# A change to a kernel

A Trainium2 kernel in raw Bass. Each change is traced through the code before it is run; then its result is given, and at the end why.

## The inputs

From the reference program:

~~~python
D_MODEL = 1024
BATCH = 1
SEQ = 512
DEPTH = 1
D_G = D_MODEL // 4
N_GROUPS = 5
D_MIX = N_GROUPS * D_G
N_SUB = 4
HEAD_DIM = D_G // N_SUB
CONV_A = 3
CONV_D = 31
CHUNK = 128
POOL_WINDOWS = (2, 4, 8, 16)
MEM_LEN = 256
LN_EPS = 1e-5
DEEPNORM_ALPHA = (2.0 * DEPTH) ** 0.25
DEEPNORM_BETA = (8.0 * DEPTH) ** -0.25
SPLIT_SIZES = (D_G, D_G, D_G, D_G, D_G, D_G, D_G, D_G, D_G, D_MIX)
D_IN = sum(SPLIT_SIZES)
SPLIT_OFFSETS = tuple(int(o) for o in np.cumsum(SPLIT_SIZES)[:-1])
DEPTH_2 = 2
N_MIXERS = 2
N_MLSTM = (DEPTH_2 + 1) // 2
N_HGRN = DEPTH_2 // 2
CHUNK_2 = 64
M_HEADS = 8
M_DV = D_MODEL // M_HEADS
M_DQK = M_DV // 2
M_QK = M_HEADS * M_DQK
M_V = M_HEADS * M_DV
M_PROJ = 2 * M_QK + 2 * M_V + 2 * M_HEADS
CONV_K = 4
IGATE_CAP = 15.0
HG_EXPAND = 128
HG_HEADS = D_MODEL // HG_EXPAND
HG_DK = HG_EXPAND
HG_DV = D_MODEL // HG_HEADS
HG_PROJ = 2 * HG_HEADS * HG_DK + 2 * D_MODEL
D_FF = 2816
N_EXPERTS = 8
TOP_K = 2
D_FF_EXPERT = D_FF // 2
EPS = 1e-6
NEG = -1e30
def setup_inputs(seed=0):
    out = dict(first_inputs(seed))
    for name, value in second_inputs(seed + 1).items():
        if name != "x":
            out[name + "_2"] = value
    return out
def setup_inputs(seed=0):
    import zlib
    import numpy as np
    out = dict(_drawn_inputs(seed))
    spreads = {}
    factors = {'mem': 3.363,
     'sg_ln_g': 8.0,
     'sg_ln_b': 8.0,
     'sg_b': 4.582,
     'pool_scale': 3.612,
     'cc_dw_b': 8.0,
     'cc_ln_g': 6.406,
     'cc_ln_b': 6.761,
     'w_kv': 3.581,
     'norm1_w_2': 5.624,
     'norm2_w_2': 3.582,
     'final_norm_w_2': 8.894,
     'm_i_bias_2': 8.0,
     'm_conv_b_2': 55.938,
     'm_norm_w_2': 8.0,
     'h_norm_w_2': 8.0}
    for name, (base, spread) in spreads.items():
        noise = np.random.default_rng([zlib.crc32(name.encode()), seed]).standard_normal(out[name].shape)
        drawn = base * np.exp(spread * noise) if base else spread * noise
        out[name] = __import__('jax').numpy.asarray(drawn.astype(out[name].dtype))
    for name, factor in factors.items():
        out[name] = (out[name] * factor).astype(out[name].dtype)
    return out
~~~

## The kernel

This version passes the check below. Parts that the changes do not touch are left out, as marked.

~~~python
from contextlib import ExitStack
import concourse.bass as bass
from concourse import mybir
F32 = mybir.dt.float32
U32 = mybir.dt.uint32
ALU = mybir.AluOpType
ACT = mybir.ActivationFunctionType
AX = mybir.AxisListType.X
P = 128
S = 512
ST = S // P
D = 1024
KD = D // P
# ... lines 14 to 16 left out
HEADS = 8
FF = 2816
FFE = FF // 2
KF = FF // P
KE = FFE // P
EXPERTS = 8
ALPHA = 2.0 ** 0.25
SLOTS = 8
SLOT = 11 * P
BANKS = 4
BIG = 1e30
# ... lines 28 to 36 stand in the diff
          ("lb", 8), ("h_norm", 8), ("mi_b", 1), ("mf_b", 1)]
CONSTS = [("ident", P), ("tri", P), ("neg", P), ("restart", S), ("pinv", 32), ("pwin", 2), ("eps5", 1),
          ("eps6", 1), ("iota", EXPERTS), ("one", 1), ("before", P), ("first_row", EXPERTS), ("tok_id", ST)]
STREAM = [("kv", 4, KD), ("in", 28, KD), ("out", 8, 10), ("m_in", 24, KD), ("m_out", 8, KD),
          ("ffn_up", 2 * KF, KD), ("ffn_down", 16, KE), ("h_in", 32, KD), ("h_out", 8, KD)]
def columns(table):
    at, out = 0, {}
    for name, n in table:
        out[name] = (at, at + n)
        at += n
    return out, at
PCOL, NPAR = columns(PARAMS)
CCOL, NCST = columns(CONSTS)
class Link:
    def __init__(self, sem):
        self.sem, self.n = sem, 0
    def on(self, eng):
        def step(ins):
            self.n += 1
            ins.then_inc(self.sem, 1)
            eng.wait_ge(self.sem, self.n)
            return ins
        return step
class Stream:
    def __init__(self):
        self.uses, self.last, self.done = [0] * SLOTS, [0] * SLOTS, 0
    def place(self, n, kt, dram):
        plan = Plan()
        plan.n, plan.kt, plan.dram = n, kt, dram
        plan.done = self.done
        plan.uses = list(self.uses)
# ... lines 68 to 75 left out
def rows(i, n):
    return slice(i * n, (i + 1) * n)
class Chip:
    def __init__(self, nc, ctx):
        self.nc, self.ctx = nc, ctx
        sb = self.sb
        self.X = sb("x_res", [P, KD, S])
        self.HN = sb("x_norm", [P, KD, S])
        self.A = sb("act", [P, 32, S])
        self.W = sb("work", [P, 18, S])
        self.ring = sb("ring", [P, SLOTS, SLOT])
# ... lines 87 to 89 left out
        self.ones256 = sb("ones256", [P, P])
        self.ones1024 = sb("ones1024", [P, P])
        self.ones = sb("ones", [P, P])
        self.lvl = sb("lvl", [P, 8, P], U32)
        self.sel = sb("sel", [HEADS, HEADS, P])
        self.sgw = sb("sgw", [P, 4, P])
        self.sgb = sb("sgb", [P, 2, P])
        self.plw = sb("plw", [P, 2, P])
        self.pw = sb("pw", [P, 2, DG])
        self.gw = sb("gw", [P, KD, 16])
        self.rw = sb("rw", [P, KD, EXPERTS])
# ... lines 101 to 108 stand in the diff
        self.d_rows = dram("normed_rows", (S, D))
        self.d_result = dram("expert_rows", (PASSES * ROWS, D))
        self.ps = ctx.enter_context(nc.psum_tensor("banks", [P, 8, S], F32))
        self.loaded = [self.sem(f"slot{s}_loaded") for s in range(SLOTS)]
        self.blocks_done = self.sem("blocks_done")
        self.evac = self.sem("blocks_out")
        self.vlink, self.alink, self.glink, self.plink = (Link(self.sem(n)) for n in
                                                          ("dve_step", "act_step", "pool_step", "pe_step"))
        self.norm_in, self.norm_mean, self.norm_cent, self.norm_sq, self.norm_var, self.norm_std = (
            self.sem(n) for n in ("norm_in", "norm_mean", "norm_centred", "norm_squared", "norm_var", "norm_std"))
        self.norms = self.means = self.waited = 0
        self.stored = self.sem("stored")
    def sb(self, name, shape, dt=F32):
        return self.ctx.enter_context(self.nc.sbuf_tensor("sb_" + name, shape, dt))
    def sem(self, name):
        return self.ctx.enter_context(self.nc.semaphore(name))
# ... lines 125 to 127 left out
    def c(self, name):
        a, b = CCOL[name]
        return self.cst[:, a:b]
def load_first(m, sp, plan):
    w = plan.kt * P
    for s in range(min(SLOTS, plan.n)):
        if plan.free[s]:
            sp.wait_ge(m.blocks_done, plan.free[s])
        sp.dma_start(m.ring[:, s, 0:w], plan.dram[s]).then_inc(m.loaded[s], 16)
def load_rest(m, sp, plan):
    w = plan.kt * P
    def load(b, s):
        sp.wait_ge(m.blocks_done, b + (plan.done + 1 - SLOTS))
        sp.dma_start(m.ring[:, s, 0:w], plan.dram[b]).then_inc(m.loaded[s], 16)
# ... lines 142 to 148 left out
def product(m, pe, plan, block, loop=True, after=None):
    def one(b, s, use):
        pe.wait_ge(m.loaded[s], use * 16 + 16 * (plan.uses[s] + 1))
        out = b + (plan.done + 1 - BANKS)
        if not isinstance(out, int) or out > 0:
            pe.wait_ge(m.evac, out)
        block(m.ps[:, s % BANKS, :], m.ring[:, s, :]).then_inc(m.blocks_done, 1)
# ... lines 156 to 179 left out
class Norm:
    def __init__(self, m, v, ones, sq, std, eps, centred, waits=True, bank=4):
# ... lines 182 to 185 left out
        self.v, self.ones, self.sq, self.std, self.eps, self.bank = v, ones, sq, std, eps, bank
        self.n = v.shape[1]
    def pe(self, m, pe):
        bank, nt = m.ps[:, self.bank, :], self.n
# ... lines 190 to 196 left out
        bank = m.ps[:, self.bank + 1, :]
# ... lines 198 to 209 left out
    def root(self, m, act):
        act.wait_ge(m.norm_var, self.k)
        m.nc.scalar.activation(self.std, m.ps[:, self.bank + 1, :], ACT.Sqrt, bias=self.eps).then_inc(m.norm_std, 1)
    def dve(self, m, dve):
        if self.mean_k:
            dve.wait_ge(m.norm_mean, self.mean_k)
            mean = m.ps[:, self.bank, :].unsqueeze(1).broadcast_to([P, self.n, S])
            m.nc.vector.tensor_tensor(self.v, self.v, mean, ALU.subtract).then_inc(m.norm_cent, 1)
# ... lines 218 to 221 left out
def give(eng, ins, sem, count):
    ins.then_inc(sem, 1)
    eng.wait_ge(sem, count)
DA, DGT, XC, XA, BA, CA, V, U, Q, GATE = 0, 2, 4, 6, 8, 10, 12, 14, 16, 18
YA, YB, YC, YD, YE = 0, 2, 4, 6, 8
def stage_setup(m, a):
    nc = m.nc
    m.s_small, m.s_x, m.s_mem, m.s_gel, m.s_const = (m.sem(n) for n in ("small_loaded", "x_loaded", "mem_loaded",
                                                                        "table_loaded", "consts_set"))
    m.s_zero = m.sem("table_cleared")
    m.memT = m.W[:, 14:18, :].rearrange("p a (b c) -> p (a b) c", c=MEM)
    with nc.Block() as block:
        @block.sync
        def _(sp):
            sp.dma_start(m.memT, a["memT"]).then_inc(m.s_mem, 16)
            load_first(m, sp, m.plans["kv"])
            sp.dma_start(m.X[:], a["xT"]).then_inc(m.s_x, 16)
        @block.scalar
        def _(act):
            for out, src in ((m.par[:], a["par"]), (m.cst[:], a["cst"]), (m.lvl[:], a["lvl"]), (m.sel[:], a["sel"]),
# ... lines 242 to 245 left out
                act.dma_start(out, src).then_inc(m.s_small, 16)
# ... lines 247 to 251 left out
            nc.scalar.activation(m.cond[:], m.p("c"), ACT.Silu).then_inc(m.alink.sem, 1)
            m.alink.n += 1
            act.wait_ge(m.alink.sem, m.alink.n)
        @block.vector
        def _(dve):
            step = m.vlink.on(dve)
            for t, v in ((m.ones128, 1 / P), (m.ones256, 1 / DG), (m.ones1024, 1 / D), (m.ones, 1.0)):
                step(nc.vector.memset(t[:], v))
        @block.gpsimd
        def _(pool):
# ... lines 262 to 267 stand in the diff
def stage_project(m):
    nc, A, W = m.nc, m.A, m.W
    chunk = [W[:, 2 + 2 * i:4 + 2 * i, :].rearrange("p a c -> p (a c)") for i in range(CHUNKS)]
    sums = [m.HN[:, 2 * i:2 * i + 2, :].rearrange("p a c -> p (a c)") for i in range(2)]
    chunk_in, chunk_used = [m.sem(f"cond_loaded{i}") for i in range(CHUNKS)], m.sem("cond_used")
    acc_ready, acc_done = m.sem("cond_summed"), m.sem("cond_out")
    kv, inn, out = m.plans["kv"], m.plans["in"], m.plans["out"]
    m.kT, m.vm = A[:, 28, :].rearrange("p (j c) -> p j c", c=MEM), A[:, 29, :].rearrange("p (t c) -> p t c", c=DG)
    m.conv = W[:, 10:12, :]
    with nc.Block() as block:
        @block.sync
        def _(sp):
            load_first(m, sp, inn)
            load_rest(m, sp, inn)
            load_first(m, sp, out)
        @block.tensor
        def _(pe):
            pe.wait_ge(m.s_mem, 16)
            keys, values = by_features(m, m.memT, KD), by_tokens(m, m.memT, KD, 2)
            turn = iter((keys, keys, values, values))
# ... lines 288 to 306 left out
        def _(act):
            step = m.alink.on(act)
            for b in range(4):
                act.wait_ge(m.blocks_done, kv.done + b + 1)
                if b < 2:
                    nc.scalar.activation(m.kT[:, b, :], m.ps[:, b, 0:MEM], ACT.Copy).then_inc(m.evac, 1)
                else:
                    nc.scalar.activation(m.vm[:, :, rows(b - 2, P)],
                                         m.ps[:, b, 0:2 * P].rearrange("p (t c) -> p t c", c=P),
                                         ACT.Copy).then_inc(m.evac, 1)
            for b in range(inn.n):
                act.wait_ge(m.blocks_done, inn.done + b + 1)
                how = (ACT.Sigmoid if DGT <= b < XC else ACT.Gelu_apprx_tanh if V <= b < Q else
                       ACT.Silu if b >= GATE else ACT.Copy)
                nc.scalar.activation(A[:, b, :], m.ps[:, b % BANKS, :], how).then_inc(m.evac, 1)
        @block.vector
        def _(dve):
            step = m.vlink.on(dve)
            ready = lambda tile: dve.wait_ge(m.evac, inn.done + tile)
            h = A[:, DA:DA + 2, :]
            nch = 2 * 6 * D // COND
            def conditioning(c):
# ... lines 329 to 331 left out
                for k in range(KD):
                    n = c * KD + k
                    dve.wait_ge(chunk_in[n % CHUNKS], 16 * (n // CHUNKS + 1))
                    src, out, w = chunk[n % CHUNKS], sums[c % 2], m.cond[:, k:k + 1]
# ... lines 336 to 388 left out
            for layer in range(2):
                for half, w in ((0, "norm1"), (1, "norm2")):
                    at = layer * 48 + half * 24 + 8
# ... lines 392 to 394 left out
def stage_mix(m):
    nc, A, W, ps = m.nc, m.A, m.W, m.ps
# ... lines 397 to 405 left out
    (vn_ready, vt_ready, vt_out, mixed, mixed_used, conv_ready, conv_act, pw_done, pool_done, score, score_top, probs,
     probs_scaled, pt_ready, pt_out, pv_done, masked, y_out) = (m.sem("mix_" + n) for n in (
# ... lines 408 to 410 left out
    with nc.Block() as block:
# ... lines 412 to 417 left out
        def _(pe):
# ... lines 419 to 443 left out
            for h in range(4):
# ... lines 445 to 455 left out
                        last = nc.tensor.transpose(ps[:, 4 + k, rows(t, P)], prob[:, t, rows(k, P)], m.c("ident"))
                last.then_inc(pt_ready, 1)
                pe.wait_ge(pt_out, h + 1)
                if h == 0:
                    pe.wait_ge(y_out, 1)
# ... lines 461 to 531 left out
    nc, step = m.nc, m.vlink.on(dve)
# ... lines 533 to 536 left out
def stage_out(m):
# ... lines 538 to 540 left out
    with nc.Block() as block:
# ... lines 542 to 550 left out
        def _(dve):
            for b in range(plan.n):
                dve.wait_ge(m.blocks_done, plan.done + b + 1)
                nc.vector.scalar_tensor_tensor(m.X[:, b, :], m.X[:, b, :], ALPHA, m.ps[:, b % BANKS, :], ALU.mult,
                                               ALU.add).then_inc(m.evac, 1)
            dve.wait_ge(m.evac, plan.done + plan.n)
# ... lines 557 to 579 left out
def stage_m_project(m):
    nc, A, W, ps = m.nc, m.A, m.W, m.ps
# ... lines 582 to 585 left out
    gates, gate_in, gate_soft, f_ready, em_in, conv_in, c_ready, cT_ready = (m.sem("m_" + n) for n in (
        "gates", "gate_rows", "gate_funcs", "forget", "floor_in", "conv_in", "decay", "decay_turned"))
    with nc.Block() as block:
# ... lines 589 to 593 left out
        def _(pe):
# ... lines 595 to 600 left out
            turn = iter([parts[0]] * 8 + [parts[1]] * 8 + [parts[0]] * 8)
# ... lines 602 to 608 left out
        def _(act):
# ... lines 610 to 614 left out
            for b in range(plan.n):
                act.wait_ge(m.blocks_done, plan.done + b + 1)
                how = ACT.Sigmoid if b >= 16 else ACT.Copy
                nc.scalar.activation(A[:, b, :], ps[:, b % BANKS, :], how).then_inc(m.evac, 1)
# ... lines 619 to 660 left out
def stage_m_heads(m):
    nc, A, W, ps, g = m.nc, m.A, m.W, m.ps, m.g
# ... lines 663 to 668 left out
    def totals(pe, h):
# ... lines 670 to 672 left out
        for bank in (6, 5):
# ... lines 674 to 676 left out
            last.then_inc(counted if bank == 6 else summed, 1)
# ... lines 678 to 748 left out
def stage_residual(m, name, act_in, kt, gate, nxt, halves=1):
    nc, plan = m.nc, m.plans[name]
    with nc.Block() as block:
# ... lines 752 to 757 left out
        def _(pe):
            parts = [by_features(m, act_in[:, h * kt:(h + 1) * kt, :], kt) for h in range(halves)]
            turn = iter(parts * plan.n)
            product(m, pe, plan, lambda bank, w: next(turn)(bank, w))
        @block.vector
        def _(dve):
            step = m.vlink.on(dve)
            for b in range(plan.n):
                dve.wait_ge(m.blocks_done, plan.done + b + 1)
                x = m.X[:, b // halves, :]
                nc.vector.scalar_tensor_tensor(x, m.ps[:, b % BANKS, :], gate(b // halves), x, ALU.mult,
                                               ALU.add).then_inc(m.evac, 1)
                if halves > 1:
                    dve.wait_ge(m.evac, plan.done + b + 1)
def stage_ffn(m):
    nc, A, W, ps = m.nc, m.A, m.W, m.ps
    plan = m.plans["ffn_up"]
    silu, = (m.sem("ffn_silu"),)
    pairs = SLOTS // 2
    with nc.Block() as block:
# ... lines 778 to 784 left out
        turns, rest = divmod(plan.n // 2, pairs)
        @block.scalar
        def _(act):
            def one(j, s):
                act.wait_ge(m.blocks_done, j * 2 + (plan.done + 1))
                out = j * 2 + (plan.done - 2)
                act.wait_ge(m.evac, out)
                nc.scalar.activation(W[:, s % 2, :], ps[:, 2 * s % BANKS, :], ACT.Silu).then_inc(silu, 1)
# ... lines 793 to 798 left out
        def _(dve):
            def one(j, s):
                dve.wait_ge(silu, j + 1)
                dve.wait_ge(m.blocks_done, j * 2 + (plan.done + 2))
                out = A[:, bass.ds(j, 1), :] if not isinstance(j, int) else A[:, j:j + 1, :]
                nc.vector.tensor_tensor(out, W[:, s % 2:s % 2 + 1, :], ps[:, (2 * s + 1) % BANKS:(2 * s + 1) % BANKS + 1, :],
                                        ALU.mult).then_inc(m.evac, 2)
# ... lines 806 to 814 left out
def stage_h_project(m):
    nc, A, W, ps = m.nc, m.A, m.W, m.ps
    plan = m.plans["h_in"]
    lb, oml, ex = m.small[:, 16:24], m.small[:, 24:32], m.small[:, 32:40]
    lb_in, lb_exp, both, log_in, log_out = (m.sem("h_" + n) for n in ("lb_in", "lb_exp", "sigmoids", "log_in", "logs"))
    with nc.Block() as block:
# ... lines 821 to 825 left out
        def _(pe):
            parts = by_features(m, m.HN, KD), by_tokens(m, m.HN, KD, ST)
            turn = iter([parts[0]] * 16 + [parts[1]] * 8 + [parts[0]] * 8)
            product(m, pe, plan, lambda bank, w: next(turn)(bank, w), loop=False)
        @block.scalar
        def _(act):
# ... lines 832 to 834 left out
            for b in range(plan.n):
                act.wait_ge(m.blocks_done, plan.done + b + 1)
                bank = ps[:, b % BANKS, :]
                if 8 <= b < 16:
                    nc.scalar.activation(W[:, b - 8, :], bank, ACT.Sigmoid, scale=-1.0).then_inc(both, 1)
                    nc.scalar.activation(A[:, b, :], bank, ACT.Sigmoid).then_inc(m.evac, 1)
                else:
                    nc.scalar.activation(A[:, b, :], bank, ACT.Copy if 16 <= b < 24 else ACT.Silu).then_inc(m.evac, 1)
# ... lines 843 to 848 left out
        def _(dve):
# ... lines 850 to 863 left out
            for h in range(HEADS):
                dve.wait_ge(m.evac, plan.done + 8 + h + 1)
# ... lines 866 to 875 left out
def stage_h_heads(m):
    nc, A, W, ps, H = m.nc, m.A, m.W, m.ps, m.HN
    t_ready, e_ready, q_ready, k_ready, level_done, level_out, edge_in, cross_in, cross_done, cross_out, \
        head_done = (m.sem("hh_" + n) for n in (
# ... lines 880 to 883 left out
    eq, ek, q1, k1, k0 = W[:, 14, :], W[:, 15, :], W[:, 16, :], W[:, 17, :], W[:, 8, 0:P]
# ... lines 885 to 1034 left out
                        take_values(h - 1)
            take(HEADS - 1, LEVELS - 1)
            for half in range(2):
                finish(HEADS - 2, half)
            take_values(HEADS - 1)
            for half in range(2):
                finish(HEADS - 1, half)
def stage_route(m):
    nc, A, W, ps = m.nc, m.A, m.W, m.ps
    tok = lambda i: W[:, i, 0:ST * EXPERTS].rearrange("p (t e) -> p t e", e=EXPERTS)
    col = lambda i: m.small[:, rows(i, ST)]
# ... lines 1046 to 1053 stand in the diff
        m.sem("r_" + n) for n in ("logits", "exp_in", "exp", "chosen", "ranks", "tables", "scattered", "row_turned",
                                  "row_out", "row_stored"))
    with nc.Block() as block:
        @block.tensor
        def _(pe):
            for t in range(ST):
                for k in range(KD):
                    last = nc.tensor.matmul(ps[:, 4, rows(t, EXPERTS)], m.HN[:, k, rows(t, P)], m.rw[:, k, :],
                                            start=(k == 0), stop=(k == KD - 1))
            last.then_inc(scored, 1)
# ... lines 1064 to 1073 left out
                    nc.tensor.matmul(ps[:, 5, rows(t, EXPERTS)], m.c("before") if s == t else m.ones[:],
                                     both[:, s, :], start=(s == 0), stop=(s == t))
# ... lines 1076 to 1080 left out
        def _(act):
            for t in range(ST):
# ... lines 1083 to 1085 left out
                act.dma_start(m.d_rows[rows(t, P), :], turned[:, t, :]).then_inc(row_stored, 16)
# ... lines 1087 to 1090 left out
        def _(pool):
            pool.wait_ge(tables, 1)
            for j in range(2):
                for t in range(ST):
                    nc.gpsimd.indirect_dma_start(
                        m.d_tokens, bass.IndirectOffsetOnAxis(ap=m.table[:, j * ST + t:j * ST + t + 1], axis=0),
                        m.table[:, 2 * ST + t:2 * ST + t + 1], None).then_inc(scattered, 16)
            pool.wait_ge(scattered, 16 * 2 * ST)
        @block.vector
        def _(dve):
# ... lines 1101 to 1103 left out
            def best(l, top, one):
                step(nc.vector.tensor_reduce(top, l, AX, ALU.max))
                step(nc.vector.tensor_tensor(eq, l, wide(top), ALU.is_equal))
                step(nc.vector.tensor_tensor(eq, eq, over("iota"), ALU.mult))
                step(nc.vector.tensor_reduce(at, eq, AX, ALU.min))
                step(nc.vector.tensor_tensor(one, over("iota"), wide(at), ALU.is_equal))
            best(logits, top1, one1)
            step(nc.vector.scalar_tensor_tensor(l2, one1, -BIG, logits, ALU.mult, ALU.add))
            best(l2, top2, one2)
            give(dve, nc.vector.tensor_tensor(both, one1, one2, ALU.add), chosen, 1)
            give(dve, nc.vector.tensor_tensor(w2, top2, top1, ALU.subtract), exp_in, 1)
            dve.wait_ge(exp_out, 1)
            step(nc.vector.tensor_scalar(w1, w2, 1.0, None, ALU.add))
            step(nc.vector.reciprocal(w1, w1))
# ... lines 1118 to 1133 stand in the diff
    nc, A, W, ps = m.nc, m.A, m.W, m.ps
    up, down = 2 * KE, KD
    total = up + down
    done = m.stream.done
# ... lines 1138 to 1283 stand in the diff
    gate2 = gate_of(m, 1, 1)
    row = lambda i: A[:, 2 * i:2 * i + 2, :].rearrange("p a c -> p (a c)")
    gathered, mixed, turned = [m.sem(f"c_gathered{t}") for t in range(ST)], m.sem("c_mixed"), m.sem("c_turned")
    with nc.Block() as block:
        @block.gpsimd
        def _(pool):
            def gather(table):
                for t in range(ST):
                    for j in range(2):
                        nc.gpsimd.indirect_dma_start(
# ... lines 1294 to 1304 stand in the diff
            step = m.vlink.on(dve)
            for t in range(ST):
                dve.wait_ge(gathered[t], 32)
                a1, a2 = row(2 * t), row(2 * t + 1)
                step(nc.vector.tensor_scalar(a1, a1, m.w12[:, t:t + 1], None, ALU.mult))
                give(dve, nc.vector.scalar_tensor_tensor(a1, a2, m.w12[:, ST + t:ST + t + 1], a1, ALU.mult, ALU.add),
                     mixed, t + 1)
            dve.wait_ge(turned, 1)
            for k in range(KD):
                step(nc.vector.scalar_tensor_tensor(m.X[:, k, :], ps[:, k, :], gate2(k), m.X[:, k, :], ALU.mult,
                                                    ALU.add))
        @block.tensor
        def _(pe):
# ... lines 1318 to 1320 left out
                    last = nc.tensor.transpose(ps[:, k, rows(t, P)], row(2 * t)[:, rows(k, P)], m.c("ident"))
            last.then_inc(turned, 1)
def stage_final(m, a):
    nc = m.nc
    norm = Norm(m, m.X[:], m.ones1024[:], m.W[:, 0:8, :], m.W[:, 8, :], m.c("eps6"), False, waits=False)
    ready = m.sem("out_ready")
    with nc.Block() as block:
# ... lines 1328 to 1340 left out
        def _(sp):
            for i in range(KD):
                sp.wait_ge(ready, i + 1)
                sp.dma_start(a["out"][:, i, :], m.HN[:, i, :]).then_inc(m.stored, 16)
            sp.wait_ge(m.stored, 16 * KD)
# ... lines 1346 to 1376 left out
def lay_out(np, i):
# ... lines 1378 to 1380 left out
    row = lambda v: np.pad(v.reshape(HEADS, 1), ((0, P - HEADS), (0, 0)))
# ... lines 1382 to 1408 left out
    m_in, up = i["m_w_in_2"][0], 2 * HEADS
    out["gw"] = tiles(m_in[:, -up:])
    order = [12, 13, 14, 15, 10, 11, 0, 1, 2, 3, 4, 5, 8, 9, 6, 7, 16, 17] + list(range(18, 28))
# ... lines 1412 to 1419 left out
    pair = lambda g, u: np.stack([weight_blocks(np, g), weight_blocks(np, u)], 1).reshape(-1, P, D)
    out["w_ffn_up"] = pair(i["ffn_w_gate_2"][0], i["ffn_w_up_2"][0])
    down = i["ffn_w_down_2"][0].reshape(2, KE, P, KD, P).transpose(3, 0, 2, 1, 4)
# ... lines 1423 to 1426 left out
def kernel(**inputs):
# ... lines 1428 to 1437 left out
    got = r.results[0]["out"]
    return np.ascontiguousarray(got.transpose(2, 1, 0)).reshape(1, S, D)
~~~

## The check

Each version is built for the chip and then run in the instruction-level simulator with its race detector on. The run must end, and the outputs must be finite and agree with the reference within bounds. A version can fail by a data race, a semaphore race, a deadlock, NaN or inf, wrong values, a read of memory that it has not written, or a refusal by the build. The simulator fills memory that was never written with NaN and refuses most reads of bytes that still belong to an earlier tile.

## Change 1, to the kernel above

~~~diff
--- before.py
+++ after.py
@@ -28,9 +28,11 @@
 COND = 1024
 CHUNKS = 4
 CAP = 192
-PASSES = -(-S // CAP)
-TAIL = CAP - P
-ROWS = EXPERTS * CAP
+CAPS = (CAP, 192, 160, 160, 144, 128, 128, 128)
+FIRST = tuple(sum(CAPS[:r]) for r in range(EXPERTS))
+GATHERS = -(-sum(CAPS) // P)
+ROWS = GATHERS * P
+PASSES = max(-(-min(S, 2 * S // max(r + 1, 2)) // CAPS[r]) for r in range(EXPERTS))
 PARAMS = [("conv_a", TAPS_A * 2), ("sg_g", 2), ("sg_b", 2), ("pool_s", 2), ("dw_w", TAPS_D * 2), ("dw_b", 2),
           ("cc_g", 2), ("cc_b", 2), ("ln_g", 8), ("ln_b", 8), ("c", 8), ("ada_b", 96), ("norm1", 16),
           ("norm2", 16), ("final", 8), ("m_conv_w", TAPS_M * 8), ("m_conv_b", 8), ("m_norm", 8),
@@ -101,8 +103,10 @@
         self.mod = sb("mod", [P, 96])
         self.cond = sb("cond", [P, KD])
         self.small = sb("small", [P, 64])
-        self.table = sb("table", [P, 3 * ST + 2 * EXPERTS + 1], U32)
-        self.zero = sb("zero", [EXPERTS, PASSES * CAP], U32)
+        self.table = sb("table", [P, 3 * ST + GATHERS + 1 + EXPERTS], U32)
+        self.rank_caps = sb("rank_caps", [P, EXPERTS])
+        self.rank_first = sb("rank_first", [P, EXPERTS])
+        self.zero = sb("zero", [EXPERTS, PASSES * ROWS // EXPERTS], U32)
         self.w12 = sb("w12", [P, 2 * ST])
         dram = lambda n, shape, dt=F32: nc.dram_tensor(n, shape, dt, kind="Internal").ap()
         self.d_tokens = dram("tokens_of_expert", (PASSES * ROWS, 1), U32)
@@ -262,6 +266,9 @@
             step = m.glink.on(pool)
             for lo, j in ((0, 64), (64, 0)):
                 step(nc.gpsimd.memset(m.plw[lo:lo + 64, :, j:j + 64], 0.0))
+            for r in range(EXPERTS):
+                step(nc.gpsimd.memset(m.rank_caps[:, r:r + 1], float(CAPS[r])))
+                step(nc.gpsimd.memset(m.rank_first[:, r:r + 1], float(FIRST[r])))
             step(nc.gpsimd.memset(m.zero[:], 0))
             pool.dma_start(m.d_tokens.rearrange("(e r) o -> e (r o)", e=EXPERTS), m.zero[:]).then_inc(m.s_zero, 16)
             pool.wait_ge(m.s_zero, 16)
@@ -1046,8 +1053,15 @@
     wide = lambda c: c.unsqueeze(2).broadcast_to([P, ST, EXPERTS])
     over = lambda n: m.c(n).unsqueeze(1).broadcast_to([P, ST, EXPERTS])
     logits, l2, eq, one1, one2, both, place = (tok(i) for i in range(7))
+    pair = lambda i: W[:, i, 64:64 + EXPERTS * EXPERTS].rearrange("p (e r) -> p e r", r=EXPERTS)
+    greater, is_rank, picked = (pair(i) for i in range(3))
+    key, rank, cap, first, limit, spare = (W[:, 3, 64 + 8 * i:72 + 8 * i] for i in range(6))
+    of_row = lambda t: t.unsqueeze(2).broadcast_to([P, EXPERTS, EXPERTS])
+    of_col = lambda t: t.unsqueeze(1).broadcast_to([P, EXPERTS, EXPERTS])
+    tokens_wide = lambda t: t.unsqueeze(1).broadcast_to([P, ST, EXPERTS])
     top1, top2, at, slot1, slot2 = (col(i) for i in range(5))
     most = m.small[:, 20:21]
+    over_at = 3 * ST + GATHERS
     w1, w2 = m.w12[:, 0:ST], m.w12[:, ST:2 * ST]
     turned = W[:, 8:16, :].rearrange("p (t a) c -> p t (a c)", t=ST)
     scored, exp_in, exp_out, chosen, placed, tables, scattered, row_ready, row_out, row_stored = (
@@ -1118,16 +1132,34 @@
             step(nc.vector.tensor_tensor(w2, w2, w1, ALU.mult))
             dve.wait_ge(placed, 1)
             ranks = ps[:, 5, 0:(ST + 1) * EXPERTS].rearrange("p (t e) -> p t e", e=EXPERTS)
-            step(nc.vector.tensor_tensor(place, ranks[:, 0:ST, :], over("first_row"), ALU.add))
+            counts = ranks[:, ST, :]
+            step(nc.vector.scalar_tensor_tensor(key, counts, float(EXPERTS), m.c("iota"), ALU.mult, ALU.subtract))
+            step(nc.vector.tensor_tensor(greater, of_col(key), of_row(key), ALU.is_gt))
+            step(nc.vector.tensor_reduce(rank, greater, AX, ALU.add))
+            step(nc.vector.tensor_scalar(rank, rank, float(-EXPERTS), None, ALU.add))
+            step(nc.vector.tensor_tensor(is_rank, of_row(rank), of_col(m.c("iota")), ALU.is_equal))
+            step(nc.vector.tensor_tensor(picked, is_rank, of_col(m.rank_caps[:]), ALU.mult))
+            step(nc.vector.tensor_reduce(cap, picked, AX, ALU.add))
+            step(nc.vector.tensor_tensor(picked, is_rank, of_col(m.rank_first[:]), ALU.mult))
+            step(nc.vector.tensor_reduce(first, picked, AX, ALU.add))
+            step(nc.vector.tensor_tensor(place, ranks[:, 0:ST, :], tokens_wide(first), ALU.add))
+            step(nc.vector.tensor_scalar(spare, cap, -1.0, float(ROWS), ALU.mult, ALU.add))
             for n in range(1, PASSES):
-                step(nc.vector.tensor_scalar(eq, ranks[:, 0:ST, :], float(n * CAP), float(ROWS - CAP), ALU.is_ge,
-                                             ALU.mult))
+                step(nc.vector.tensor_scalar(limit, cap, float(n), None, ALU.mult))
+                step(nc.vector.tensor_tensor(eq, ranks[:, 0:ST, :], tokens_wide(limit), ALU.is_ge))
+                step(nc.vector.tensor_tensor(eq, eq, tokens_wide(spare), ALU.mult))
                 step(nc.vector.tensor_tensor(place, place, eq, ALU.add))
             for one, slot in ((one1, slot1), (one2, slot2)):
                 step(nc.vector.tensor_tensor(one, one, place, ALU.mult))
                 step(nc.vector.tensor_reduce(slot, one, AX, ALU.add))
-            step(nc.vector.tensor_reduce(most, ranks[:, ST, :], AX, ALU.max))
-            step(nc.vector.tensor_copy(m.table[:, 3 * ST + 2 * EXPERTS:], most))
+            step(nc.vector.tensor_tensor(cap, counts, cap, ALU.subtract))
+            step(nc.vector.tensor_reduce(most, cap, AX, ALU.max))
+            step(nc.vector.tensor_scalar(most, most, 0.0, None, ALU.max))
+            step(nc.vector.tensor_copy(m.table[:, over_at:over_at + 1], most))
+            step(nc.vector.tensor_tensor(picked, is_rank, of_row(m.c("iota")), ALU.mult))
+            step(nc.vector.tensor_reduce(key, picked.rearrange("p e r -> p r e"), AX, ALU.add))
+            step(nc.vector.tensor_scalar(key, key, float(EXPERTS), None, ALU.add))
+            step(nc.vector.tensor_copy(m.table[:, over_at + 1:over_at + 1 + EXPERTS], key))
             step(nc.vector.tensor_copy(m.table[:, 2 * ST:3 * ST], m.c("tok_id")))
             give(dve, nc.vector.tensor_copy(m.table[:, 0:2 * ST], m.small[:, 3 * ST:5 * ST]), tables, 1)
 def stage_experts(m, a):
@@ -1138,146 +1170,179 @@
     used = [len(range(s, total, SLOTS)) for s in range(SLOTS)]
     uses = list(m.stream.uses)
     per_pass = EXPERTS * total
-    rows_of = lambda i: m.table[:, 3 * ST + i * EXPERTS:3 * ST + (i + 1) * EXPERTS]
-    most = m.table[0:1, 3 * ST + 2 * EXPERTS:3 * ST + 2 * EXPERTS + 1]
-    tokens = m.d_tokens.rearrange("(p e r) o -> p r (e o)", e=EXPERTS, r=CAP)
+    over_at = 3 * ST + GATHERS
+    over = m.table[0:1, over_at:over_at + 1]
+    token_rows = m.table[:, 3 * ST:3 * ST + GATHERS]
+    tokens = m.d_tokens.rearrange("(p t q) o -> p q (t o)", t=GATHERS, q=P)
     order = m.sem("e_order")
-    BUFS = 4
-    got = [(W[:, 4 * i:4 * i + 2, :].rearrange("p a c -> p (a c)"),
-            W[0:TAIL, 4 * i + 2:4 * i + 4, :].rearrange("p a c -> p (a c)")) for i in range(BUFS)]
-    three = lambda t: t.rearrange("p a c -> p (a c)").rearrange("p (k c) -> p k c", c=CAP)
+    BUFS = 8
+    got = [W[:, 2 * i:2 * i + 2, :].rearrange("p a c -> p (a c)") for i in range(BUFS)]
+    got_used = [len(range(i, GATHERS, BUFS)) for i in range(BUFS)]
     flat = A[:].rearrange("p a c -> p (a c)")
-    hid = flat[:, 24 * S:24 * S + KE * CAP].rearrange("p (k c) -> p k c", c=CAP)
-    yT = three(A[:, 29:32, :])
+    xT = flat[:, 0:KD * ROWS].rearrange("p (k c) -> p k c", c=ROWS)
+    hid = flat[:, KD * ROWS:KD * ROWS + KE * CAP].rearrange("p (k c) -> p k c", c=CAP)
+    yT = flat[:, KD * ROWS + KE * CAP:KD * ROWS + (KE + KD) * CAP].rearrange("p (k c) -> p k c", c=CAP)
     silu_t = [W[:, 16 + i, 0:CAP] for i in range(2)]
-    out_rows = [m.HN[:, 0:2, :], m.HN[0:TAIL, 2:4, :]]
-    idx_in, got_in, turned, turned_out, silu, hidden, y_out, y_turned, y_rows, y_stored, gathers = (
-        m.sem("e_" + n) for n in ("rows_in", "gathered", "turned", "turned_out", "silu", "hidden", "y", "y_turned",
-                                  "y_rows", "y_stored", "pass_done"))
+    out_rows = [(m.HN[:, 4 * i:4 * i + 2, :], m.HN[:, 4 * i + 2:4 * i + 4, :]) for i in range(2)]
+    need = [-(-(FIRST[r] + CAPS[r]) // P) for r in range(EXPERTS)]
+    stores = [0]
+    for r in range(EXPERTS):
+        stores.append(stores[-1] + (2 if CAPS[r] > P else 1))
+    idx_in, turned, turned_out, silu, y_turned, y_copied, y_stored = (
+        m.sem("e_" + n) for n in ("rows_in", "turned", "turned_out", "silu", "y_turned", "y_copied", "y_stored"))
     got_sem = [m.sem(f"e_gathered{i}") for i in range(BUFS)]
     def passes(eng, body):
         body(0)
-        n = eng.value_load(most, min_val=0, max_val=S)
-        with eng.If(n > CAP):
+        n = eng.value_load(over, min_val=0, max_val=S)
+        with eng.If(n > 0):
             with eng.Fori(1, PASSES) as p:
                 body(p)
+    def first_pass(p):
+        return isinstance(p, int)
     with nc.Block() as block:
         @block.gpsimd
         def _(pool):
             def body(p):
-                if not isinstance(p, int):
-                    pool.wait_ge(y_stored, p * (32 * EXPERTS) + 16)
-                pool.dma_start(rows_of(0), tokens[p, 0:P, :],
-                               allow_slow_non_contiguous=True).then_inc(idx_in, 16)
-                pool.dma_start(rows_of(1)[0:TAIL, :], tokens[p, P:CAP, :],
-                               allow_slow_non_contiguous=True).then_inc(idx_in, 16)
-                pool.wait_ge(idx_in, p * 32 + 32)
+                if not first_pass(p):
+                    pool.wait_ge(y_stored, p * (16 * stores[EXPERTS]))
+                    pool.sem_inc(order, 1)
+                pool.dma_start(token_rows, tokens[p], allow_slow_non_contiguous=True).then_inc(idx_in, 16)
+                pool.wait_ge(idx_in, p * 16 + 16)
                 pool.sem_inc(order, 1)
-                for e in range(EXPERTS):
-                    if e >= BUFS:
-                        pool.wait_ge(turned, p * EXPERTS + (e - BUFS + 1))
+                for i in range(GATHERS):
+                    if i >= BUFS:
+                        pool.wait_ge(turned, p * GATHERS + (i - BUFS + 1))
                         pool.sem_inc(order, 1)
-                    for i, n in ((0, P), (1, TAIL)):
-                        nc.gpsimd.indirect_dma_start(
-                            got[e % BUFS][i], None, m.d_rows,
-                            bass.IndirectOffsetOnAxis(ap=rows_of(i)[0:n, e:e + 1], axis=0)
-                        ).then_inc(got_sem[e % BUFS], 16)
+                    nc.gpsimd.indirect_dma_start(
+                        got[i % BUFS], None, m.d_rows,
+                        bass.IndirectOffsetOnAxis(ap=token_rows[:, i:i + 1], axis=0)
+                    ).then_inc(got_sem[i % BUFS], 16)
             passes(pool, body)
         @block.sync
         def _(sp):
+            expert = [sp.value_load(m.table[0:1, over_at + 1 + r:over_at + 2 + r], min_val=0, max_val=EXPERTS - 1)
+                      for r in range(EXPERTS)]
             def body(p):
-                with sp.Fori(0, EXPERTS) as e:
+                for r in range(EXPERTS):
                     for b in range(total):
                         s = b % SLOTS
                         prev = b - SLOTS if b >= SLOTS else (used[s] - 1) * SLOTS + s - total
-                        sp.wait_ge(m.blocks_done, p * per_pass + e * total + (done + prev + 1))
-                        src = a["w_moe_up"][e * up + b] if b < up else a["w_moe_down"][e * down + (b - up)]
+                        sp.wait_ge(m.blocks_done, p * per_pass + (r * total + done + prev + 1))
+                        src = (a["w_moe_up"][expert[r] * up + b] if b < up else
+                               a["w_moe_down"][expert[r] * down + (b - up)])
                         w = D if b < up else FFE
                         sp.dma_start(m.ring[:, s, 0:w], src).then_inc(m.loaded[s], 16)
             passes(sp, body)
         @block.tensor
         def _(pe):
             def body(p):
-                for e in range(EXPERTS):
-                    pe.wait_ge(got_sem[e % BUFS], p * (32 * (EXPERTS // BUFS)) + 32 * (e // BUFS + 1))
-                    if not isinstance(p, int) or e:
-                        pe.wait_ge(turned_out, p * EXPERTS + e)
+                def turn(i):
+                    pe.wait_ge(got_sem[i % BUFS], p * (16 * got_used[i % BUFS]) + 16 * (i // BUFS + 1))
+                    if not first_pass(p) or i >= 2:
+                        pe.wait_ge(turned_out, p * GATHERS + (i - 1))
                     for k in range(KD):
-                        bank, col = 4 + k // 2, (k % 2) * CAP
-                        nc.tensor.transpose(ps[:, bank, col:col + P], got[e % BUFS][0][:, rows(k, P)], m.c("ident"))
-                        last = nc.tensor.transpose(ps[:, bank, col + P:col + CAP], got[e % BUFS][1][:, rows(k, P)],
-                                                   m.c("ident")[0:TAIL, 0:TAIL])
+                        last = nc.tensor.transpose(ps[:, 4 + 2 * (i % 2) + k // 4, rows(k % 4, P)],
+                                                   got[i % BUFS][:, rows(k, P)], m.c("ident"))
                     last.then_inc(turned, 1)
-                pe.wait_ge(turned_out, p * EXPERTS + EXPERTS)
-                pe.sem_inc(order, 1)
-                with pe.Fori(0, EXPERTS) as e:
+                def turn_result(r):
+                    pe.wait_ge(m.evac, p * per_pass + (r * total + done + total))
+                    pe.wait_ge(turned_out, p * GATHERS + need[min(r + 1, EXPERTS - 1)])
+                    for k in range(KD):
+                        last = nc.tensor.transpose(ps[:, 4 + k // 4, rows(k % 4, P)], yT[:, k, 0:P], m.c("ident"))
+                    tail = CAPS[r] - P
+                    for k in range(KD if tail else 0):
+                        last = nc.tensor.transpose(ps[0:tail, 6 + k // 4, rows(k % 4, P)], yT[:, k, P:CAPS[r]],
+                                                   m.c("ident"))
+                    last.then_inc(y_turned, 1)
+                if not first_pass(p):
+                    pe.wait_ge(y_copied, p * stores[EXPERTS])
+                    pe.sem_inc(order, 1)
+                for i in range(need[0]):
+                    turn(i)
+                for r in range(EXPERTS):
+                    base, cap = r * total + done, CAPS[r]
+                    pe.wait_ge(turned_out, p * GATHERS + need[r])
+                    pe.sem_inc(order, 1)
                     for b in range(total):
                         s = b % SLOTS
-                        pe.wait_ge(m.loaded[s], p * (16 * used[s] * EXPERTS) + e * (16 * used[s]) +
-                                   16 * (uses[s] + b // SLOTS + 1))
+                        if b == 4 and r:
+                            turn_result(r - 1)
+                        if b == up:
+                            if r and r < EXPERTS - 1:
+                                pe.wait_ge(y_copied, p * stores[EXPERTS] + stores[r])
+                                pe.sem_inc(order, 1)
+                            for i in range(need[r], need[min(r + 1, EXPERTS - 1)]):
+                                turn(i)
+                            pe.wait_ge(m.evac, p * per_pass + (base + up))
+                            pe.sem_inc(order, 1)
+                        pe.wait_ge(m.loaded[s], p * (16 * used[s] * EXPERTS) + 16 * (uses[s] + r * used[s] + b // SLOTS + 1))
                         prev = b - BANKS if b >= BANKS else max(range(b, total, BANKS)) - total
-                        pe.wait_ge(m.evac, p * per_pass + e * total + (done + prev + 1))
+                        pe.wait_ge(m.evac, p * per_pass + (base + prev + 1))
                         kt = KD if b < up else KE
-                        if b == up:
-                            pe.wait_ge(hidden, p * (KE * EXPERTS) + e * KE + KE)
                         for k in range(kt):
-                            act = flat[:, bass.ds(e * (3 * S) + k * CAP, CAP)] if b < up else hid[:, k, :]
-                            last = nc.tensor.matmul(ps[:, b % BANKS, 0:CAP], m.ring[:, s, rows(k, P)], act,
+                            act = xT[:, k, FIRST[r]:FIRST[r] + cap] if b < up else hid[:, k, 0:cap]
+                            last = nc.tensor.matmul(ps[:, b % BANKS, 0:cap], m.ring[:, s, rows(k, P)], act,
                                                     start=(k == 0), stop=(k == kt - 1))
                         last.then_inc(m.blocks_done, 1)
-                    pe.wait_ge(m.evac, p * per_pass + e * total + (done + total))
-                    pe.wait_ge(turned_out, p * EXPERTS + EXPERTS)
-                    pe.wait_ge(y_rows, p * EXPERTS + e + 1)
-                    for k in range(KD):
-                        nc.tensor.transpose(ps[:, 4 + k // 4, rows(k % 4, P)], yT[:, k, 0:P], m.c("ident"))
-                        last = nc.tensor.transpose(ps[0:TAIL, 6 + k // 4, rows(k % 4, P)], yT[:, k, P:CAP],
-                                                   m.c("ident"))
-                    last.then_inc(y_turned, 1)
+                turn_result(EXPERTS - 1)
             passes(pe, body)
         @block.scalar
         def _(act):
             def body(p):
-                for e in range(EXPERTS):
-                    act.wait_ge(turned, p * EXPERTS + (e + 1))
-                    give(act, nc.scalar.activation(
-                        flat[:, 3 * S * e:3 * S * (e + 1)].rearrange("p (b c) -> p b c", c=2 * CAP),
-                        ps[:, 4:8, 0:2 * CAP], ACT.Copy), turned_out, p * EXPERTS + (e + 1))
-                with act.Fori(0, EXPERTS) as e:
-                    base = p * per_pass + e * total
+                def take_turned(i):
+                    act.wait_ge(turned, p * GATHERS + (i + 1))
+                    pair = 4 + 2 * (i % 2)
+                    nc.scalar.activation(xT[:, :, rows(i, P)],
+                                         ps[:, pair:pair + 2, :].rearrange("p a (b c) -> p (a b) c", c=P),
+                                         ACT.Copy).then_inc(turned_out, 1)
+                def take_result(r):
+                    n, tail = stores[r], CAPS[r] - P
+                    act.wait_ge(y_turned, p * EXPERTS + (r + 1))
+                    if not first_pass(p) or r >= 2:
+                        freed = stores[r - 1] if r else stores[EXPERTS - 1] - stores[EXPERTS]
+                        act.wait_ge(y_stored, p * (16 * stores[EXPERTS]) + 16 * freed)
+                    main, rest = out_rows[r % 2]
+                    nc.scalar.activation(main, ps[:, 4:6, :], ACT.Copy).then_inc(y_copied, 1)
+                    if tail:
+                        nc.scalar.activation(rest[0:tail], ps[0:tail, 6:8, :], ACT.Copy).then_inc(y_copied, 1)
+                    act.wait_ge(y_copied, p * stores[EXPERTS] + stores[r + 1])
+                    row = p * ROWS + FIRST[r]
+                    act.dma_start(m.d_result[bass.ds(row, P), :],
+                                  main.rearrange("p a c -> p (a c)")).then_inc(y_stored, 16)
+                    if tail:
+                        act.dma_start(m.d_result[bass.ds(row + P, tail), :],
+                                      rest[0:tail].rearrange("p a c -> p (a c)")).then_inc(y_stored, 16)
+                for i in range(need[0]):
+                    take_turned(i)
+                for r in range(EXPERTS):
+                    base, cap = r * total + done, CAPS[r]
                     for j in range(KE):
-                        act.wait_ge(m.blocks_done, base + (done + 2 * j + 1))
-                        act.wait_ge(m.evac, base + (done + 2 * (j - 1) if j > 1 else done + 2 * (j - 1 + KE) - total))
-                        nc.scalar.activation(silu_t[j % 2], ps[:, 2 * j % BANKS, 0:CAP], ACT.Silu).then_inc(silu, 1)
+                        if j == 2 and r:
+                            take_result(r - 1)
+                        act.wait_ge(m.blocks_done, p * per_pass + (base + 2 * j + 1))
+                        act.wait_ge(m.evac, p * per_pass + (base + max(2 * (j - 1), 0)))
+                        nc.scalar.activation(silu_t[j % 2][:, 0:cap], ps[:, 2 * j % BANKS, 0:cap],
+                                             ACT.Silu).then_inc(silu, 1)
+                    for i in range(need[r], need[min(r + 1, EXPERTS - 1)]):
+                        take_turned(i)
                     for d in range(down):
                         b = up + d
-                        act.wait_ge(m.blocks_done, base + (done + b + 1))
-                        nc.scalar.activation(yT[:, d, :], ps[:, b % BANKS, 0:CAP], ACT.Copy).then_inc(m.evac, 1)
-                    act.wait_ge(y_turned, p * EXPERTS + e + 1)
-                    act.wait_ge(y_stored, p * (32 * EXPERTS) + e * 32 + 16)
-                    nc.scalar.activation(out_rows[0], ps[:, 4:6, :], ACT.Copy).then_inc(y_out, 1)
-                    nc.scalar.activation(out_rows[1], ps[0:TAIL, 6:8, :], ACT.Copy).then_inc(y_rows, 1)
-                    act.wait_ge(y_out, p * EXPERTS + e + 1)
-                    act.wait_ge(y_rows, p * EXPERTS + e + 2)
-                    row = p * (EXPERTS * CAP) + e * CAP
-                    for i, n, at in ((0, P, 0), (1, TAIL, P)):
-                        act.dma_start(m.d_result[bass.ds(row + at, n), :],
-                                      out_rows[i].rearrange("p a c -> p (a c)")).then_inc(y_stored, 16)
-                act.wait_ge(y_stored, p * (32 * EXPERTS) + (32 * EXPERTS + 16))
-            act.sem_inc(y_rows, 1)
-            act.sem_inc(y_stored, 16)
+                        act.wait_ge(m.blocks_done, p * per_pass + (base + b + 1))
+                        nc.scalar.activation(yT[:, d, 0:cap], ps[:, b % BANKS, 0:cap], ACT.Copy).then_inc(m.evac, 1)
+                take_result(EXPERTS - 1)
+                act.wait_ge(y_stored, p * (16 * stores[EXPERTS]) + 16 * stores[EXPERTS])
+                act.sem_inc(order, 1)
             passes(act, body)
         @block.vector
         def _(dve):
             def body(p):
-                with dve.Fori(0, EXPERTS) as e:
-                    base = p * per_pass + e * total
+                for r in range(EXPERTS):
+                    base, cap = r * total + done, CAPS[r]
                     for j in range(KE):
-                        dve.wait_ge(silu, p * (KE * EXPERTS) + e * KE + (j + 1))
-                        dve.wait_ge(m.blocks_done, base + (done + 2 * j + 2))
-                        nc.vector.tensor_tensor(hid[:, j, :], silu_t[j % 2], ps[:, (2 * j + 1) % BANKS, 0:CAP],
-                                                ALU.mult).then_inc(m.evac, 2)
-                        dve.wait_ge(m.evac, base + (done + 2 * j + 2))
-                        dve.sem_inc(hidden, 1)
+                        dve.wait_ge(silu, p * (KE * EXPERTS) + (r * KE + j + 1))
+                        dve.wait_ge(m.blocks_done, p * per_pass + (base + 2 * j + 2))
+                        nc.vector.tensor_tensor(hid[:, j, 0:cap], silu_t[j % 2][:, 0:cap],
+                                                ps[:, (2 * j + 1) % BANKS, 0:cap], ALU.mult).then_inc(m.evac, 2)
             passes(dve, body)
 def stage_combine(m):
     nc, A, W, ps = m.nc, m.A, m.W, m.ps
@@ -1294,11 +1359,11 @@
                             row(2 * t + j), None, table,
                             bass.IndirectOffsetOnAxis(ap=m.table[:, j * ST + t:j * ST + t + 1], axis=0)
                         ).then_inc(gathered[t], 16)
-            most = m.table[0:1, 3 * ST + 2 * EXPERTS:3 * ST + 2 * EXPERTS + 1]
-            n = pool.value_load(most, min_val=0, max_val=S)
-            with pool.If(n > CAP):
+            over = m.table[0:1, 3 * ST + GATHERS:3 * ST + GATHERS + 1]
+            n = pool.value_load(over, min_val=0, max_val=S)
+            with pool.If(n > 0):
                 gather(m.d_result)
-            with pool.If(n <= CAP):
+            with pool.If(n <= 0):
                 gather(m.d_result[0:ROWS, :])
         @block.vector
         def _(dve):
~~~

### Trace

1. Hunks in order.
 - Constants: CAPS, FIRST, GATHERS, ROWS and PASSES replace a uniform CAP.
 - `Chip`: `table` grows to 31 columns, `rank_caps` and `rank_first` are new, and `zero` is reshaped.
 - `stage_setup`: 16 Pool memsets.
 - `stage_route`, names: scratch in W planes 0-3 from column 64 on.
 - `stage_route`, DVE: ranks experts by count, builds `place`, the overflow word and the expert order.
 - `stage_experts`: ten 128-row gathers, experts unrolled by rank, banks 4-7 shared by row turns and result turns, `out_rows` doubled. Semaphores `turned`, `turned_out`, `y_turned`, `y_copied` and `y_stored` are recounted; `hidden`, `y_out` and `y_rows` are gone.
 - `stage_combine`: reads the overflow word.

2. Numbers. CAPS = 192, 192, 160, 160, 144, 128, 128, 128, sum 1232. FIRST = 0, 192, 384, 544, 704, 848, 976, 1104. GATHERS = 10, ROWS = 1280. PASSES = ceil(512/192) = 3, and ranks 2-7 need 3, 2, 2, 2, 2, 1. need = 2, 3, 5, 6, 7, 8, 9, 10. stores = 0, 2, 4, 6, 8, 10, 11, 12, 13.

3. SBUF. `zero` falls from 576 to 480 words (384 bytes less); `table` gains 8 bytes and the rank tiles 64. There is net shrinkage. In A, xT takes 10240 floats, hid ends at 12352 and yT at 13888, inside 16384. The zeroing view is 8 x 480 = 3840 = PASSES*ROWS.

4. Setup memsets write every column of `rank_caps` and `rank_first`, each waited through `glink`, in an earlier Block. They are written before `stage_route` reads them.

5. Route arithmetic. `best` takes a min of `eq*iota`, so iota must be negative, e-8. key = 8*count - iota is unique per expert. `greater[e,r] = key[r] > key[e]`; the sum over r gives the rank, and after -8 it compares with iota[r]. cap and first are then picked correctly. With n passes exceeded, place = first + rank + n*(1280 - cap) = n*1280 + first + (rank - n*cap), which matches `d_tokens` and `d_result`. The order row is the sum over e of `is_rank*iota[e]`, plus 8, giving e. `cap` is overwritten only after its last use. Each operation has at most one PSUM tensor, and each is stepped. Scratch: `tok` ends at column 32 and pairs use 64-127 of planes 0-2. No overlap.

6. SP. `expert[r]*up + b` reaches at most 7*22 + 21 = 175, the last block. For total = 30, slot 0 has used = 4 and prev = -6 at b = 0; the wait is base-5. It agrees with the preceding expert's block 24. Fine.

7. PE banks 0-3. b = 0 waits evac base-1, b = 1 waits base. At b = up = 22, evac must reach base+22, so every hid write is done before the down blocks; this replaces `hidden`. DVE adds 2 per pair and ACT 1 per down block, and the two phases are separated by these waits. `silu_t`: j = 2 waits base+2, which frees slot 0. Closed.

8. Banks 4-7. turn(0) and turn(1) precede rank 0. At b = 22 of rank 0, turn(2) waits `turned_out` 1, so pair 4,5 is free. At rank 1, b = 4, `turn_result(0)` runs after `turned_out` 3; at b = 22 PE waits `y_copied` 2 before turn(3). Rank 7 skips that wait, but turn_result(7) waits for evac base+30, which ACT posts after take_result(6) and its own `y_copied` wait. Closed.

9. Could ACT and PE block each other? At rank 1, ACT stops at j = 2 for `y_turned` 1. PE posts it before block 4, needing only evac = base and `turned_out` 3, both already reached. No cycle. Gather 8 waits `turned` 1 and gather 9 waits 2, both posted at the start.

10. yT of rank 1 is written after ACT has waited `y_turned` 1, so PE's reads of rank 0 are over. hid of rank 1 is written behind `blocks_done`, past the down matmuls of rank 0.

11. `out_rows` reuse. Removed code waited `y_stored` at e*32 + 16 with one initial 16, so every earlier store had to be complete. The new code has:
 `if not first_pass(p) or r >= 2: freed = stores[r - 1] if r else ...`
 `act.wait_ge(y_stored, p * (16 * stores[EXPERTS]) + 16 * freed)`
 Pass 0:
 - take_result(0) starts two stores from buffer 0 (128 and 64 rows), worth 32 on completion.
 - take_result(1) waits on nothing here and starts two from buffer 1, worth another 32.
 - take_result(2) waits `y_stored` >= 16*stores[1] = 32, then overwrites buffer 0.

12. Can that 32 be reached without rank 0's stores? Four DMAs, 64 increments in all, are issued on one semaphore before the wait, and nothing between them waits on `y_stored`. Rank 1's two stores alone give 32, or partial counts of all four can. The Trainium skill's DMA page says completion is not FIFO per issuing engine, and that two DMAs in flight sharing one semaphore can fill each other's count, so each in-flight slot needs its own. Does another path order them? `y_copied` and `y_turned` concern the ACT copy and the PE, not the store's reads of HN. Time passes, but no edge exists. The wait can be met by different increments, and the ACT copy into `main` is then unordered against the store still reading it.

13. It repeats: take_result(3) waits 64 with 96 outstanding at most, take_result(6) waits 160 with 176. Other waits in this stage are sound: `got_sem` is one per buffer, `idx_in` waits its full count, and the last `y_stored` wait is 16*13, everything.

14. Combine. Rank stores cover rows 0-1231 of each pass, while `m.d_result[0:ROWS, :]` spans 1280. Rows 1232-1279 are never written. Indices point only at assigned slots below 1232 (or the same offset in later passes), so the rows fetched are written. If the simulator judged the whole source view, the 48 rows would be an unwritten read; the split on `n` hints at such a concern, but no printed line settles it. It would come later than step 12 in any case.

15. Weighing. Routing, bank sharing and block counts close. The fault met first is the shared `y_stored` count with two result buffers in flight, seen at the third result of pass 0 on any routing. A detector that works from ordering should name the wait at 32 as one that different stores can satisfy; the overwritten `out_rows` buffer is the data-race face of the same fault. The unwritten tail rows rank second. The forecast is a semaphore race.

Verdict before the run: it fails with a semaphore race (chance of passing: 12 in 100).

### Result

The version failed with a semaphore race.

~~~text
SemaphoreRace: Activation (I-17451) waits for semaphore $201 e_y_stored >= 32, which can be met by Activation (I-17337) (incremented it to 16), Activation (I-17338) (incremented it to 32) and also by Activation (I-17396) (incremented it to 48), Activation (I-17397) (incremented it to 64): on hardware the wait may pass after either.
~~~

## Trying a fix

Steps 11 and 12 found this: `e_y_stored >= 32` is the rank 2 wait, I-17337/I-17338 are rank 0's two stores, and I-17396/I-17397 are rank 1's. Each `out_rows` buffer needs its own semaphore and running total; the pool wait and the pass-end wait must then check both.

~~~diff
--- before.py
+++ after.py
@@ -1189,6 +1189,9 @@
     for r in range(EXPERTS):
         stores.append(stores[-1] + (2 if CAPS[r] > P else 1))
-    idx_in, turned, turned_out, silu, y_turned, y_copied, y_stored = (
-        m.sem("e_" + n) for n in ("rows_in", "turned", "turned_out", "silu", "y_turned", "y_copied", "y_stored"))
+    put = [16 * (stores[r + 1] - stores[r]) for r in range(EXPERTS)]
+    put_all = [sum(put[i::2]) for i in range(2)]
+    idx_in, turned, turned_out, silu, y_turned, y_copied = (
+        m.sem("e_" + n) for n in ("rows_in", "turned", "turned_out", "silu", "y_turned", "y_copied"))
+    y_stored = [m.sem(f"e_y_stored{i}") for i in range(2)]
     got_sem = [m.sem(f"e_gathered{i}") for i in range(BUFS)]
     def passes(eng, body):
@@ -1205,5 +1208,6 @@
             def body(p):
                 if not first_pass(p):
-                    pool.wait_ge(y_stored, p * (16 * stores[EXPERTS]))
+                    for i in range(2):
+                        pool.wait_ge(y_stored[i], p * put_all[i])
                     pool.sem_inc(order, 1)
                 pool.dma_start(token_rows, tokens[p], allow_slow_non_contiguous=True).then_inc(idx_in, 16)
@@ -1300,6 +1304,5 @@
                     act.wait_ge(y_turned, p * EXPERTS + (r + 1))
                     if not first_pass(p) or r >= 2:
-                        freed = stores[r - 1] if r else stores[EXPERTS - 1] - stores[EXPERTS]
-                        act.wait_ge(y_stored, p * (16 * stores[EXPERTS]) + 16 * freed)
+                        act.wait_ge(y_stored[r % 2], p * put_all[r % 2] + sum(put[r % 2:r:2]))
                     main, rest = out_rows[r % 2]
                     nc.scalar.activation(main, ps[:, 4:6, :], ACT.Copy).then_inc(y_copied, 1)
@@ -1309,8 +1312,8 @@
                     row = p * ROWS + FIRST[r]
                     act.dma_start(m.d_result[bass.ds(row, P), :],
-                                  main.rearrange("p a c -> p (a c)")).then_inc(y_stored, 16)
+                                  main.rearrange("p a c -> p (a c)")).then_inc(y_stored[r % 2], 16)
                     if tail:
                         act.dma_start(m.d_result[bass.ds(row + P, tail), :],
-                                      rest[0:tail].rearrange("p a c -> p (a c)")).then_inc(y_stored, 16)
+                                      rest[0:tail].rearrange("p a c -> p (a c)")).then_inc(y_stored[r % 2], 16)
                 for i in range(need[0]):
                     take_turned(i)
@@ -1331,5 +1334,6 @@
                         nc.scalar.activation(yT[:, d, 0:cap], ps[:, b % BANKS, 0:cap], ACT.Copy).then_inc(m.evac, 1)
                 take_result(EXPERTS - 1)
-                act.wait_ge(y_stored, p * (16 * stores[EXPERTS]) + 16 * stores[EXPERTS])
+                for i in range(2):
+                    act.wait_ge(y_stored[i], p * put_all[i] + put_all[i])
                 act.sem_inc(order, 1)
             passes(act, body)
~~~

Each buffer's next stores are issued only after a wait that counts all its earlier ones, so no other DMA can meet it. Even ranks total 112 and odd ranks 96 per pass, and the pass-end wait takes both. One semaphore is added. The main remaining risk is step 14: rows 1232-1279 of `m.d_result[0:ROWS, :]` are unwritten, and a check over the whole source view would refuse the gather in `stage_combine`. The other bank and block counts close. Chance of passing: 62 in 100.

The patched version passed the check.

The run confirms the cause: with a semaphore for each `out_rows` buffer the check passes, though the patched version was not run on a chip. The patch cures the fault. It adds no order beyond what reuse of a buffer needs, and two results still stay in flight. The pass also answers the forecast's main risk: the unwritten rows lie in the source view of either gather, and the one that the run took was not refused. Passes beyond the first may not have run, so their totals are not proven.

## Why change 1 failed

A wait for a count of DMA completions not already waited for is sound only if each increment it did not count comes after the wait or after the counted ones. The Trainium skill's DMA page gives the ground: completion is not FIFO per issuing engine. A chip could be harmed: the activation may overwrite rows that a store is still reading. The kernel before the change waited for every earlier store before each reuse.

The trace in hindsight. The forecast was right, and by the real cause; steps 11 and 12 decided it. Step 13's totals hold as increments issued, not as increments outstanding: 64 against 96, 160 against 176. Step 1 lists `y_copied` as recounted, but it is new in this change. Step 14's doubt is answered by the patched version: no printed line writes rows 1232 to 1279 there either, both gathers' views include them, and the check passed with the one gather that its value of `n` selects. The data race of step 15 was not shown by a run, as the check stopped at the semaphore.

To carry over. When a change lets two DMA result buffers be in flight, check each wait that frees a buffer: sum every increment that is not ordered after the wait and ask whether its count can be reached without one of the stores that it is meant to cover. A completion semaphore for each buffer is one way to rule that out; a wait for every store issued so far is another, with less overlap.
